# A change to a kernel

A Trainium2 kernel in Tile. Each change is traced through the code before it is run; then its result is given, and at the end why.

## The inputs

From the reference program:

~~~python
D_MODEL = 1024
BATCH = 1
SEQ = 2048
DEPTH = 1
CHUNK = 64
Q_BLOCK = 2 * CHUNK
HEAD_DIM = 64
MIX_WIDTH = D_MODEL
RWKV_WIDTH = MIX_WIDTH // 2
SB_WIDTH = MIX_WIDTH - RWKV_WIDTH
RWKV_HEADS = RWKV_WIDTH // HEAD_DIM
SB_HEADS = SB_WIDTH // HEAD_DIM
DECAY_LORA = 64
AAA_LORA = 64
GATE_LORA = 128
D_FF = 4 * D_MODEL
RMS_EPS = 1e-5
GN_EPS = 64e-5
RWKV_COLS = 3 * RWKV_WIDTH + DECAY_LORA + AAA_LORA + GATE_LORA
SB_COLS = 3 * SB_WIDTH
IN_COLS = RWKV_COLS + SB_COLS
kernel_name = "hybrid_rwkv7_stickbreak_block"
_first_inputs = setup_inputs
_narrow_inputs = setup_inputs
~~~

The reference program's inputs, by name, type and shape:

~~~text
x: float32 [1, 2048, 1024]
ln1_g: float32 [1, 1024]
w_in: float32 [1, 1024, 3328]
tok_mu: float32 [1, 1792]
w0: float32 [1, 512]
w_decay_up: float32 [1, 64, 512]
a0: float32 [1, 512]
w_aaa_up: float32 [1, 64, 512]
w_gate_up: float32 [1, 128, 512]
k_k: float32 [1, 512]
k_a: float32 [1, 512]
r_k: float32 [1, 8, 64]
gn_w: float32 [1, 512]
gn_b: float32 [1, 512]
sb_gain: float32 [1, 512]
w_out: float32 [1, 1024, 1024]
ln2_g: float32 [1, 1024]
w_up: float32 [1, 1024, 4096]
w_down: float32 [1, 4096, 1024]
lnf_g: float32 [1024]
~~~

## The kernel

This version passes the check below. Parts that the changes do not touch are left out, as marked.

~~~python
from contextlib import ExitStack
import numpy as np
import concourse.bass as bass
import concourse.tile as tile
from concourse import mybir
from concourse.masks import make_identity
F32 = mybir.dt.float32
F32R = mybir.dt.float32r
BF16 = mybir.dt.bfloat16
AF = mybir.ActivationFunctionType
ALU = mybir.AluOpType
PS = bass.MemoryType.PSUM
T, D, FF = 2048, 1024, 4096
def split_w(nc,pool,tag,src,shape,name,bufs=2,hi_eng='act',fbufs=None):
# ... lines 15 to 26 left out
def rstd_of(nc,pool,ssq,n,eps,consts,name,shape=[128,1],rt=""):
# ... lines 28 to 32 left out
def norm_T(nc,pool,psT,xt,gb,hT,tt,consts,name,tag='tr',bufs=1,inplace=False,jtag='junk',jbufs=1,xn=None):
# ... lines 34 to 36 left out
    nc.scalar.activation(junk,xt,AF.Square,accum_out=ssq)
    rs=rstd_of(nc,pool,ssq,D,1e-5,consts,name,rt='x')
    if inplace: xn=xt
    elif xn is None: xn=pool.tile([128,1024],F32,tag="xn",name="xn"+name,bufs=bufs)
# ... lines 41 to 48 left out
def stage3(tc,consts,x,ys,w_out,g2,w_up,w_down,gf,gnw,gnb,gaincol,out,x2d,VB=1):
    yd,vrd,bond,gd,sbd=ys
    nc=tc.nc; V=nc.vector; P=nc.gpsimd; A=nc.scalar; TE=nc.tensor
    with ExitStack() as ctx:
        rctx=ExitStack()
        rp=rctx.enter_context(tc.tile_pool(name="s3r",bufs=1,reuse_waits="tile",side="right"))
# ... lines 55 to 58 left out
        sp0=ctx.enter_context(tc.tile_pool(name="s3",bufs=1,reuse_waits="tile"))
        pp=ctx.enter_context(tc.tile_pool(name="p3",bufs=1,reuse_waits="tile",space=PS))
        hTs={}; accs={}
        def mixed(gt,sp,rp):
            n=f"{gt}"; rows=slice(128*gt,128*gt+128)
            yt=rp.tile([128,1024],F32,tag="yin",name="y3_"+n,bufs=2)
            vt=rp.tile([128,512],F32,tag="vin",name="v3_"+n,bufs=VB)
# ... lines 66 to 76 left out
            for k in (2,3,0,1):
                sq=rp.tile([128,4,64],F32,tag="gsq",name=f"gsq{n}{k}",bufs=1)
                A.activation(sq,y8[:,4*k:4*k+4],AF.Square)
                V.tensor_reduce(out=s[:,4*k:4*k+4],in_=sq,op=ALU.add,axis=mybir.AxisListType.X)
            P.tensor_scalar(s[:,0:8],s[:,0:8],1.0/64,64e-5,ALU.mult,ALU.add)
            P.tensor_scalar(s[:,8:16],s[:,8:16],1.0/64,1e-5,ALU.mult,ALU.add)
            P.tensor_tensor(out=s,in0=s,in1=consts['mhalf'][:,0:1].to_broadcast([128,16]),op=ALU.pow)
            V.tensor_tensor(out=y8,in0=y8,in1=per(s),op=ALU.mult)
            v8=vt.rearrange("p (h d) -> p h d",d=64)
            P.tensor_tensor(out=v8,in0=v8,in1=per(bo),op=ALU.mult)
            P.tensor_tensor(out=vt,in0=vt,in1=gnbb,op=ALU.add)
            P.tensor_tensor(out=yr,in0=yr,in1=gnwb,op=ALU.mult)
            V.tensor_tensor(out=yr,in0=yr,in1=vt,op=ALU.add)
# ... lines 90 to 96 stand in the diff
            yh=sp.tile([128,8,128],F32R,tag="yh",name=f"yh{gt}",bufs=2)
            yl=sp.tile([128,8,128],F32R,tag="yl",name=f"yl{gt}",bufs=2)
            for g in range(2):
                ps=pp.tile([128,4,128],F32,tag="tr",name=f"ytr{gt}{g}",bufs=2)
                for j in range(4):
                    TE.transpose(ps[:,j],yt[:,128*(4*g+j):128*(4*g+j+1)],consts['ident'])
                A.copy(yh[:,4*g:4*g+4],ps)
                V.tensor_tensor(out=yl[:,4*g:4*g+4],in0=ps,in1=yh[:,4*g:4*g+4].bitcast(F32),op=ALU.subtract)
            return yh,yl,xt
# ... lines 106 to 112 stand in the diff
                    V.tensor_tensor(out=dst[:,512*n:512*n+512],in0=ps,in1=xt[:,512*n:512*n+512],op=ALU.add)
                    if half and n: nc.sync.dma_start(out=x2d[128*tt:128*tt+128],in_=dst)
        g2b=sp0.tile([128,1024],F32,name="g2b"); nc.sync.dma_start(out=g2b,in_=g2.to_broadcast([128,1024]))
        def new_h(half,b):
            hTs[half,b]=[sp0.tile([128,8,512],F32R,tag=f"hT{b}{k}",name=f"hT{half}{b}{k}") for k in range(2)]
        def up(half,c,sp):
            gs=[]; ws=[]
            for f in range(2):
                ft=2*c+f
                gs.append([sp.tile([128,1024],F32R,tag=f"g{k}{f}",name=f"g{k}{half}{ft}",bufs=2) for k in "hl"])
                ws.append(split_w(nc,mw,"wu",w_up[ft],[128,8,128],f"wu{half}{ft}"))
            for f,b in ([(0,0),(1,0),(0,1),(1,1)] if c==0 else [(0,0),(0,1),(1,0),(1,1)]):
                wh,wl=ws[f]; gh,gl=gs[f]; n=f"{half}{2*c+f}{b}"; bl=slice(512*b,512*b+512)
                hT=hTs[half,b]
                ps=pp.tile([128,512],F32,tag="up",name="up"+n,bufs=3)
                for kt in range(8):
# ... lines 129 to 136 left out
        def down(half,c,gs,sp,after=None):
            ws=[split_w(nc,sp,"wd",w_down[128*(2*c+f):128*(2*c+f)+128],[128,1024],f"wd{half}{2*c+f}",hi_eng='dve') for f in range(2)]
            for tt in range(8):
                for n in range(2):
                    ps=pp.tile([128,512],F32,tag="dn",name=f"dn{half}{c}{tt}{n}",bufs=3)
                    for f in range(2):
                        gh,gl=gs[f]; wh,wl=ws[f]
                        mm3(nc,ps,gh[:,128*tt:128*tt+128],gl[:,128*tt:128*tt+128],wh[:,512*n:512*n+512],wl[:,512*n:512*n+512],f==0,f==1)
                    a=accs[half][tt][:,512*n:512*n+512]
                    V.tensor_tensor(out=a,in0=a,in1=ps,op=ALU.add)
                if after: after(tt)
        def final(half,tt,sp):
            a=accs[half][tt]
            o=sp.tile([128,1024],F32,tag="xn" if tt%2 or not half else "wdf",name=f"fo{half}{tt}",bufs=2)
            ssq=sp.tile([128,2],F32,tag="ssqf",name=f"fssq{half}{tt}",bufs=4)
            for n in range(2):
                sl=slice(512*n,512*n+512)
                A.activation(o[:,sl],a[:,sl],AF.Square,accum_out=ssq[:,n:n+1])
            rs=sp.tile([128,1],F32,tag="rsf",name=f"frs{half}{tt}",bufs=4)
# ... lines 156 to 162 stand in the diff
                    A.activation(o[:,sl],a[:,sl],AF.Copy,scale=rs)
                    P.tensor_tensor(out=o[:,sl],in0=o[:,sl],in1=gfb[:,sl],op=ALU.mult)
                else: V.scalar_tensor_tensor(out=o[:,sl],in0=a[:,sl],scalar=rs,in1=gfb[:,sl],op0=ALU.mult,op1=ALU.mult)
                nc.sync.dma_start(out=out[r0:r0+128,sl],in_=o[:,sl])
        accs[0]=[sp0.tile([128,1024],F32,tag=f"acc{i}",name=f"acc0_{i}") for i in range(8)]
        mw=ctx.enter_context(tc.tile_pool(name="s3u",bufs=1,reuse_waits="tile"))
        with tc.tile_pool(name="s3w",bufs=1,reuse_waits="tile") as wp:
            new_h(0,0)
            woh=[sp0.tile([128,8,512],F32R,tag=f"hT1{n}",name=f"wo{n}") for n in range(2)]
            wo=[[[woh[n][:,kt] for kt in range(8)] for n in range(2)],wol]
            for n,k in [(n,k) for n in range(2) for k in range(4)]:
# ... lines 174 to 200 left out
        gfb=ctx.enter_context(tc.tile_pool(name="s3g",bufs=1,reuse_waits="tile",side="right")).tile([128,1024],F32,name="gfb"); nc.sync.dma_start(out=gfb,in_=gf.to_broadcast([128,1024]))
        with tc.tile_pool(name="s3m",bufs=1,reuse_waits="tile") as mp:
            for c in range(16):
                gs=up(0,c,mp)
                if c==15:
                    for b in range(2):
                        new_h(1,b)
                        for tt in range(4):
                            xt=mp.tile([128,1024],F32,tag="xn",name=f"x2r{b}{tt}",bufs=2)
                            nc.sync.dma_start(out=xt,in_=x2d[128*(4*b+tt):128*(4*b+tt)+128])
                            norm_T(nc,mp,pp,xt,g2b,hTs[1,b],tt,consts,f"m1{b}{tt}",inplace=True)
                down(0,c,gs,mp,after=(lambda tt: final(0,tt,mp)) if c==15 else None)
            accs[1]=[sp0.tile([128,1024],F32,tag=f"acc{i}",name=f"acc1_{i}") for i in range(8)]
            for i in range(8): nc.sync.dma_start(out=accs[1][i],in_=x2d[128*i:128*i+128])
            for c in range(16):
                gs=up(1,c,mp)
                down(1,c,gs,mp,after=(lambda tt: final(1,tt,mp)) if c==15 else None)
def mk_consts(tc,cp):
    nc=tc.nc
    c={}
# ... lines 221 to 265 stand in the diff
                if c0>=2*u+2: continue
                tr=pt.tile([128,2,256],F32,tag="tr",name=f"tr{n}{kt}{u}",bufs=2)
                for h in range(2):
                    for i in range(c0,2*u+2):
                        ga,o=gas[i]
                        TE.transpose(tr[:,h,128*(i-2*u):128*(i-2*u)+128],ga[:,h,o+128*kt:o+128*kt+128],consts['ident'])
                th=sp.tile([128,2,256],F32,tag="th",name=f"th{n}{kt}{u}",bufs=g['TH'])
                q=slice(128*(c0-2*u),256); qq=slice(128*c0,256*u+256)
                cnt[1]+=1
                if cnt[1]%8 in g['DV']: V_.tensor_copy(out=th[:,:,q],in_=tr[:,:,q])
                else: A.copy(th[:,:,q],tr[:,:,q])
                for h in range(2):
                    TE.matmul(OT[64*h:64*h+64,qq],lhsT=V[:,kt,64*h:64*h+64],rhs=th[:,h,q],start=j==b and kt==0 and u==0,stop=j==0 and kt==3 and u==1,skip_group_check=True)
        def finish(b,hp,OT):
            n=f"{b}{hp}"
            ots=sp.tile([128,512],F32,tag="ots",name="ots"+n,bufs=2)
            V_.tensor_copy(out=ots,in_=OT)
            o=pt.tile([128,4,128],F32,tag="tr",name="o"+n,bufs=2)
            for i in range(4): TE.transpose(o[:,i],ots[:,128*i:128*i+128],consts['ident'])
            osb=sp.tile([128,4,128],F32,tag="osb",name="osb"+n,bufs=2)
            A.copy(osb,o)
            nc.sync.dma_start(out=sbd[512*b:512*b+512,128*hp:128*hp+128].rearrange("(i p) d -> p i d",i=4),in_=osb)
        late=[None]
        def step(new):
# ... lines 290 to 310 stand in the diff
    m=cp.tile([128,128],F32R,name="cmask"); c['cmask']=m
    nc.gpsimd.memset(m.bitcast(F32),0.0)
    nc.gpsimd.affine_select(m,m.bitcast(F32),pattern=[[-1,128]],base=0,channel_multiplier=1,compare_op=ALU.is_gt,fill=-1e30)
C_DEC=float(np.exp(-0.5))
def rw_consts(tc,cp,c,smalls,wd,wa):
    nc=tc.nc
    sm=cp.tile([128,34],F32,name="smalls"); nc.sync.dma_start(out=sm,in_=smalls[:,0:34])
    c['mu']=sm[:,0:14]
    c['omu']=cp.tile([128,14],F32,name="omu"); nc.vector.tensor_scalar(c['omu'],sm[:,0:14],-1.0,1.0,ALU.mult,ALU.add)
    hv=cp.tile([128,16],F32,name="halves"); nc.vector.tensor_scalar_mul(hv,sm[:,14:30],0.5)
    c['w0h']=hv[:,0:4]; c['a0h']=hv[:,4:8]; c['kkh']=hv[:,8:12]; c['kah']=hv[:,12:16]; c['kk']=sm[:,22:26]
    c['kar']=cp.tile([128,4],F32,name="kar"); nc.vector.tensor_scalar(c['kar'],hv[:,12:16],-1.0,1.0,ALU.mult,ALU.add)
    c['sel']=cp.tile([128,2],F32,name="sel"); nc.vector.memset(c['sel'],0.0)
    nc.vector.memset(c['sel'][0:64,0:1],1.0); nc.vector.memset(c['sel'][64:128,1:2],1.0)
    c['selrk']=cp.tile([128,4,2],F32,name="selrk")
    for pr in range(4): nc.vector.tensor_scalar_mul(c['selrk'][:,pr],c['sel'],sm[:,30+pr:31+pr])
# ... lines 327 to 341 left out
    c['last']=cp.tile([128,14],F32,name="last"); nc.vector.memset(c['last'],0.0)
def inproj_h(nc,sp,pp,w_in,ct,hT,name,bufs=3,fb=2,WB=(2,2,2),c_hp=None):
    ps=pp.tile([128,512],F32,tag="mm",name=f"ip{name}",bufs=bufs)
    for hv in range(2):
# ... lines 346 to 352 left out
        for k in range(4):
            kt=4*hv+k
            mm3(nc,ps,wh[:,k],wl[:,k],hT[0][:,kt],hT[1][:,kt],kt==0,kt==7)
    return ps
def sb_proj(nc,sp,pp,w_in,kd,qd,vd,b,hT,c,pairs,inproj,tb=3):
    for pr in pairs:
        n=f"{b}{pr}"
        for ct,dst in ((18,kd),(14,qd)):
            ps=inproj(nc,sp,pp,w_in,ct+pr,hT,f"s{ct}"+n,bufs=tb)
            t=sp.tile([128,512],F32,tag="stg",name=f"qk{ct}"+n,bufs=c["SB"])
            with c['hp']():
                if ct==18: nc.scalar.copy(t,ps)
                else: nc.vector.tensor_copy(out=t,in_=ps)
            nc.sync.dma_start(out=dst[pr][:,512*b:512*b+512],in_=t)
        ps=inproj(nc,sp,pp,w_in,22+pr,hT,"sv"+n,bufs=tb)
        vt=sp.tile([128,512],F32,tag="stg",name="vt"+n,bufs=c["SB"])
        with c['hp'](): nc.scalar.copy(vt,ps)
        ps=pp.tile([128,4,128],F32,tag="mm",name="vT"+n,bufs=tb)
        for tt in range(4):
            nc.tensor.transpose(ps[:,tt],vt[:,128*tt:128*tt+128],c['ident'])
# ... lines 373 to 387 stand in the diff
        def t256(tag,name,bufs=TB): return sp.tile([128,256],F32,tag=tag,name=name,bufs=bufs)
        def shifted(ct,hT,n,tag,bufs,halves=False):
            ps=inproj_h(nc,sp,pp,w_in,ct,hT,n,WB=WB,c_hp=hp)
            with hp():
              pm=sp.tile([128,513],F32,tag="pm",name="pm"+n,bufs=2)
              P.tensor_copy(out=pm[:,0:1],in_=c['last'][:,ct:ct+1])
              A.activation(pm[:,1:513],ps,AF.Copy,scale=c['mu'][:,ct:ct+1])
              P.tensor_copy(out=c['last'][:,ct:ct+1],in_=pm[:,512:513])
              r=[]
              w=256 if halves else 512
              for i in range(512//w):
                o=sp.tile([128,w],F32,tag=tag,name=f"{tag}{n}{i}",bufs=bufs)
                V.scalar_tensor_tensor(out=o,in0=ps[:,w*i:w*i+w],scalar=c['omu'][:,ct:ct+1],in1=pm[:,w*i:w*i+w],op0=ALU.mult,op1=ALU.add)
# ... lines 401 to 407 stand in the diff
            rs,ks,vs=(t[:,tk] for t in rkv)
            uv=pp.tile([128,2,256],F32,tag="t",name="u"+n,bufs=3); u=uv[:,0]; vt=uv[:,1].rearrange("p (c d) -> p c d",d=128)
            as_=pp.tile([128,264],F32,tag="t",name="a"+n,bufs=3); a=as_[:,0:256]; st=as_[:,256:264].rearrange("p (c j) -> p c j",j=2)
            TE.matmul(u,lhsT=c['wda'][0:64,128*pr:128*pr+128],rhs=LW[0:64,tk],start=True,stop=True)
            TE.matmul(a,lhsT=c['wda'][64:128,128*pr:128*pr+128],rhs=LW[64:128,tk],start=True,stop=True)
            sg=t256("sg","sg"+n); A.activation(sg,u,AF.Tanh,scale=0.5,bias=c['w0h'][:,pr:pr+1])
            V.tensor_scalar(sg,sg,0.5,0.5,ALU.mult,ALU.add)
            ta=t256("ta","ta"+n); A.activation(ta,a,AF.Tanh,scale=0.5,bias=c['a0h'][:,pr:pr+1])
            V.tensor_tensor_scan(sg,c['smask'],sg,0.0,ALU.mult,ALU.add)
            Dt=sp.tile([128,4,65],F32,tag="Dt",name="Dt"+n,bufs=TB)
            V.memset(Dt[:,:,0:1],1.0)
            A.activation(Dt[:,:,1:65],sg.rearrange("p (c t) -> p c t",t=64),AF.Exp,scale=-C_DEC)
            V.tensor_copy(out=DC[:,:,pr],in_=Dt[:,:,64])
            Di=sg; A.activation(Di,sg,AF.Exp,scale=C_DEC)
            sq=t256("sq","sq"+n,1); A.activation(sq,ks,AF.Square,scale=c['kk'][:,pr:pr+1])
            for ch in range(4):
                ab=64 if ch%2==0 else 0
                TE.matmul(st[ab:ab+64,ch],lhsT=sq[:,64*ch:64*ch+64],rhs=c['sel'],start=True,stop=True)
            for e in range(2):
                ab=64 if e==0 else 0
                V.tensor_scalar_max(rnb[ab:ab+64,e::2],st[ab:ab+64,e::2],1e-24)
                V.reciprocal(rnb[ab:ab+64,e::2],rnb[ab:ab+64,e::2])
            km=t256("km","km"+n); V.tensor_scalar(km,ta,c['kah'][:,pr:pr+1],c['kar'][:,pr:pr+1],ALU.mult,ALU.add)
# ... lines 431 to 437 stand in the diff
            V.tensor_tensor(out=AR[:,:,0:4:3],in0=v4(rs),in1=D4[:,:,:,1:65],op=ALU.mult)
            rk=rs; P.tensor_tensor(out=rk,in0=rs,in1=km,op=ALU.mult)
            V.scalar_tensor_tensor(out=AR[:,:,1:3],in0=v4(kkh),scalar=-2.0,in1=D4[:,:,:,0:64],op0=ALU.mult,op1=ALU.mult)
            V.tensor_tensor(out=BK[:,:,0:4:3],in0=v4(km),in1=v4(Di),op=ALU.mult)
# ... lines 442 to 450 stand in the diff
            rk,AR,BK,rnb=first
            bt=pp.tile([128,2,2],F32,tag="t",name="bt"+n,bufs=3)
# ... lines 453 to 459 stand in the diff
                    TE.matmul(p1[j][:,ch],lhsT=BK[64*j:64*j+64,ch//2,2*(ch%2):2*(ch%2)+2],rhs=AR[64*j:64*j+64,ch//2,2*(ch%2):2*(ch%2)+2],start=True,stop=True)
# ... lines 461 to 466 stand in the diff
                    ab=64 if e==0 else 0
                    for q in range(2):
                        o=ab+32*q
                        (P.tensor_copy if ASE=='p' else A.copy)(out=AS[o:o+32,cc],in_=P1[cc][o:o+32,e,:,o:o+32])
            nc.sync.dma_start(out=scr['A'][b][hf][pr].rearrange("c p t -> p c t"),in_=AS.rearrange("p c j t -> p (c j) t"))
            bsv=BK.rearrange("p c (e h) t -> p (c e) (h t)",e=2); BS=BK.rearrange("p c (e h) t -> p (c e) h t",e=2)
            P.tensor_tensor(out=bsv,in0=bsv,in1=DC[:,:,pr:pr+1].to_broadcast([128,4,128]),op=ALU.mult)
# ... lines 474 to 551 stand in the diff
            hT=[sp.tile([128,8,512],F32R,tag=f"hT{k}",name=f"hT{b}{k}",bufs=1) for k in range(2)]
            for tt in range(4):
                gt=4*b+tt; tk=slice(128*tt,128*tt+128); xs=[]
                ssq=sp.tile([128,2],F32,tag="ssq",name=f"ssq{gt}",bufs=4)
                for g in range(2):
                    xt=t512("rr" if tt<2 else "kk",f"x1_{gt}{g}",4); xs.append(xt)
                    with tc.high_priority(offset=6000 if gt==0 else 4000) if b==0 else ExitStack():
                        nc.sync.dma_start(out=xt,in_=x[128*gt:128*gt+128,512*g:512*g+512])
                    with tc.high_priority(offset=HH):
                        junk=sp.tile([128,512],BF16,tag="junk",name=f"junk{gt}{g}",bufs=1)
                        A.activation(junk,xt,AF.Square,accum_out=ssq[:,g:g+1])
                with tc.high_priority(offset=HH):
                    rs=sp.tile([128,1],F32,tag="rsx",name=f"rs{gt}",bufs=4)
                    P.tensor_tensor(out=rs,in0=ssq[:,0:1],in1=ssq[:,1:2],op=ALU.add)
                    P.tensor_scalar(rs,rs,1.0/D,1e-5,ALU.mult,ALU.add)
# ... lines 567 to 575 left out
        def lora(b,hT):
            LW=shifted(12,hT,f"w{b}","LW",LB)
            A.activation(LW[0:64],LW[0:64],AF.Tanh)
            return LW
        def pair(b,hT,pr):
            return (shifted(pr,hT,f"r{b}{pr}","rr",4),shifted(4+pr,hT,f"k{b}{pr}","kk",4),shifted(8+pr,hT,f"v{b}{pr}","vv",4))
        def gate(b,hT):
            GT=shifted(13,hT,f"g{b}","stg",SB)
            A.activation(GT,GT,AF.Tanh,scale=0.5)
            P.tensor_scalar(GT,GT,0.5,0.5,ALU.mult,ALU.add)
            wgs=t512("stg",f"wg{b}",SB); nc.sync.dma_start(out=wgs,in_=wg)
            for tt in range(4):
                g=pp.tile([128,512],F32,tag="mm",name=f"g{b}{tt}",bufs=3)
                TE.matmul(g,lhsT=GT[:,128*tt:128*tt+128],rhs=wgs,start=True,stop=True)
                gs=t512("stg",f"gs{b}{tt}",SB)
                A.copy(gs,g)
                nc.sync.dma_start(out=gd[512*b+128*tt:512*b+128*tt+128],in_=gs)
# ... lines 593 to 624 stand in the diff
    nc = tc.nc
    with ExitStack() as ctx:
        cp = ctx.enter_context(tc.tile_pool(name="c", bufs=1))
        dp = ctx.enter_context(tc.tile_pool(name="dr", bufs=1, space=bass.MemoryType.DRAM))
        c = mk_consts(tc, cp)
        dram = lambda name, shape: dp.tile(shape, F32, name=name)
        kd, qd = dram("kd", [4, 128, T]), dram("qd", [4, 128, T])
        vd = [dram(f"vd{h}", [128, 16, 128]) for h in range(4)]
        scr = {k: [[dram(f"scr{k}{b}{h}", [4, 4, 128, 32]) for h in range(2)] for b in range(4)] for k in "AX"}
        yd, vrd, gd, sbd = (dram(n, [T, 512]) for n in ("yd", "vrd", "gd", "sbd"))
        bond = dram("bond", [T, 8])
        x2d = dram("x2d", [T // 2, D])
# ... lines 637 to 646 stand in the diff
def by_column_tile(w):
    k, n = w.shape
    return np.ascontiguousarray(w.reshape(k // 128, 128, n // 128, 128).transpose(2, 1, 0, 3))
def kernel(**inputs):
    import concourse.bacc as bacc
    from concourse.bass_utils import run_bass_kernel_spmd
    i = {k: np.asarray(v) for k, v in inputs.items()}
    arrays = {
        "x": i["x"][0],
        "smalls": np.concatenate([columns(i[k]) for k in ("tok_mu", "w0", "a0", "k_k", "k_a", "r_k", "sb_gain")], axis=1),
        "w_in": by_column_tile(i["w_in"][0]),
        "wd": i["w_decay_up"][0],
        "wa": i["w_aaa_up"][0],
        "wg": i["w_gate_up"][0],
# ... lines 661 to 677 left out
~~~

## The check

Each version is built for the chip and then run in the instruction-level simulator with its race detector on. The run must end, and the outputs must be finite and agree with the reference within bounds. A version can fail by a data race, a semaphore race, a deadlock, NaN or inf, wrong values, a read of memory that it has not written, or a refusal by the build. The simulator fills memory that was never written with NaN and refuses most reads of bytes that still belong to an earlier tile. Tile gives a tile its slot at its first write; tiles of one tag take their slots in the order in which the code first writes them, while other ready work may be reordered; a deadlock over slots is found when the kernel is built.

## Change 1, to the kernel above

~~~diff
--- before.py
+++ after.py
@@ -90,7 +90,7 @@
             V.tensor_tensor(out=yr,in0=yr,in1=gt_,op=ALU.mult)
             return yt
         def prep(half,tt,sp,rp):
-            gt=half*8+tt
+            gt=8-half*8+tt
             yt=mixed(gt,sp,rp)
             xt=rp.tile([128,1024],F32,tag="xin",name=f"x3_{gt}",bufs=2)
             nc.sync.dma_start(out=xt,in_=x[128*gt:128*gt+128])
@@ -106,7 +106,7 @@
         def outproj(half,tiles,wo):
             for n in range(2):
                 for tt,(yh,yl,xt) in tiles:
-                    gt=half*8+tt; dst=xt if half else accs[0][tt]
+                    gt=8-half*8+tt; dst=xt if half else accs[0][tt]
                     ps=pp.tile([128,512],F32,tag="dn",name=f"op{gt}{n}",bufs=3)
                     for kt in range(8):
                         mm3(nc,ps,yh[:,kt],yl[:,kt],wo[0][n][kt],wo[1][:,kt,512*n:512*n+512],kt==0,kt==7)
@@ -156,7 +156,7 @@
             P.tensor_tensor(out=rs,in0=ssq[:,0:1],in1=ssq[:,1:2],op=ALU.add)
             P.tensor_scalar(rs,rs,1.0/D,1e-5,ALU.mult,ALU.add)
             P.tensor_tensor(out=rs,in0=rs,in1=consts['mhalf'],op=ALU.pow)
-            r0=1024*half+128*tt
+            r0=1024*(1-half)+128*tt
             for n in range(2):
                 sl=slice(512*n,512*n+512)
                 if n and tt<7:
@@ -221,45 +221,46 @@
     c['ident']=cp.tile([128,128],F32,name="ident"); make_identity(nc,c['ident'])
     c['mhalf']=cp.tile([128,1],F32,name="mhalf"); nc.gpsimd.memset(c['mhalf'],-0.5)
     return c
-def stage2(tc,consts,kd,qd,vd,sbd,cfg=None):
+def stage2(tc,consts,kd,qd,vd,sbd,rw,scr,vrd,yd,cfg=None):
     nc=tc.nc; V_=nc.vector; A=nc.scalar; P=nc.gpsimd; TE=nc.tensor
-    g=dict(GA=9,E=6,TH=4,QB=3,DV=(1,4,7))
+    g=dict(GA=8,E=6,TH=4,QB=2,DV=(1,4,7),KV=4,CB=3)
     g.update(cfg or {})
     with ExitStack() as ctx:
         sp=ctx.enter_context(tc.tile_pool(name="s2",bufs=1,reuse_waits="tile"))
         pz=ctx.enter_context(tc.tile_pool(name="p2z",bufs=1,reuse_waits="tile",space=PS))
         pp=ctx.enter_context(tc.tile_pool(name="p2",bufs=1,reuse_waits="tile",space=PS))
         pt=ctx.enter_context(tc.tile_pool(name="p2t",bufs=1,reuse_waits="tile",space=PS,side="right"))
+        pc=ctx.enter_context(tc.tile_pool(name="p2c",bufs=1,reuse_waits="tile",space=PS,side="right"))
         keeps=[sp.tile([128,2,513],F32,name=f"keep{i}") for i in range(2)]
         for k in keeps: P.memset(k[:,:,512:513],1.0)
-        pad=pp.tile([128,1],F32,name="pad"); V_.memset(pad,0.0)
-        kv={}; cnt=[0,0]
-        def load(hp,j):
-            K=sp.tile([128,512],F32,name=f"K{hp}{j}"); V=sp.tile([128,4,128],F32,name=f"V{hp}{j}")
+        cnt=[0,0]
+        def load(b,hp,j):
+            n=f"{b}{hp}{j}"
+            K=sp.tile([128,512],F32,tag="K",name="K"+n,bufs=g['KV']); V=sp.tile([128,4,128],F32,tag="V",name="V"+n,bufs=g['KV'])
             nc.sync.dma_start(out=K,in_=kd[hp][:,512*j:512*j+512])
             nc.sync.dma_start(out=V,in_=vd[hp][:,4*j:4*j+4])
-            kv[hp,j]=(K,V)
-        def front(b,hp,j,Q,carry,i):
-            n=f"{b}{hp}{j}"; K=kv[hp,j][0]
+            return K,V
+        def front(b,hp,j,Q,K,carry,i):
+            n=f"{b}{hp}{j}"
             W=128*(i+1) if j==b else 512; o=512-W
+            s=keeps[cnt[0]%2]; cnt[0]+=1
             z=pz.tile([128,2,512],F32,tag="z",name=f"z{n}{i}",bufs=2)
             for h in range(2):
                 TE.matmul(z[:,h,0:W],lhsT=Q[64*h:64*h+64,128*i:128*i+128],rhs=K[64*h:64*h+64,0:W],start=True,stop=j<b,skip_group_check=True)
             if j==b:
                 for h in range(2): TE.matmul(z[:,h,W-128:W],lhsT=consts['identr'],rhs=consts['cmask'],start=False,stop=True,skip_group_check=True)
-            s=keeps[cnt[0]%2]; cnt[0]+=1
             A.activation(s[:,:,o:512],z[:,:,0:W],AF.Sigmoid,scale=-0.125)
             ga=sp.tile([128,2,512],F32,tag="ga",name=f"ga{n}{i}",bufs=g['GA'])
             A.activation(ga[:,:,o:512],z[:,:,0:W],AF.Sigmoid,scale=0.125)
             E=sp.tile([128,2,513],F32,tag="E",name=f"E{n}{i}",bufs=g['E'])
             for h in range(2):
                 init=1.0 if j==b else carry[i][h]
-                V_.tensor_tensor_scan(E[:,h,o:513][:,::-1],s[:,h,o:513][:,::-1],pad.to_broadcast([128,W+1]),init,ALU.mult,ALU.bypass)
+                V_.tensor_tensor_scan(E[:,h,o:513][:,::-1],s[:,h,o:513][:,::-1],z[:,h,0:1].to_broadcast([128,W+1]),init,ALU.mult,ALU.bypass)
             P.tensor_tensor(out=ga[:,:,o:512],in0=ga[:,:,o:512],in1=E[:,:,o+1:513],op=ALU.mult)
             carry[i]=[E[:,h,o:o+1] for h in range(2)]
             return ga,o
-        def back(b,hp,j,gas,OT,kt):
-            n=f"{b}{hp}{j}"; V=kv[hp,j][1]
+        def back(b,hp,j,V,gas,OT,kt):
+            n=f"{b}{hp}{j}"
             i0=kt if j==b else 0; q0=128*i0
             for u in range(2):
                 c0=max(i0,2*u)
@@ -290,21 +291,84 @@
             prev,late[0]=late[0],new
             for i in range(4):
                 if new:
-                    b,hp,j,Q,carry,gas,st=new
-                    gas.append(front(b,hp,j,Q,carry,i))
+                    b,hp,j,Q,K,V,carry,gas,st=new
+                    gas.append(front(b,hp,j,Q,K,carry,i))
                 if prev:
-                    b,hp,j,Q,carry,gas,st=prev
+                    b,hp,j,Q,K,V,carry,gas,st=prev
                     if j==b and i==0: st.append(pp.tile([128,512],F32,tag="OT",name=f"OT{b}{hp}",bufs=1))
-                    back(b,hp,j,gas,st[0],i)
+                    back(b,hp,j,V,gas,st[0],i)
                     if j==0 and i==3: finish(b,hp,st[0])
-        for b in range(4):
-            for hp in range(4):
-                load(hp,b)
-                Q=sp.tile([128,512],F32,tag="Q",name=f"Q{b}{hp}",bufs=g['QB'])
-                nc.sync.dma_start(out=Q,in_=qd[hp][:,512*b:512*b+512])
-                carry=[None]*4; st=[]
-                for j in range(b,-1,-1): step((b,hp,j,Q,carry,[],st))
-        step(None)
+                yield
+        def attention():
+            for b in range(4):
+                for hp in range(4):
+                    Q=sp.tile([128,512],F32,tag="Q",name=f"Q{b}{hp}",bufs=g['QB'])
+                    nc.sync.dma_start(out=Q,in_=qd[hp][:,512*b:512*b+512])
+                    carry=[None]*4; st=[]
+                    for j in range(b,-1,-1): yield from step((b,hp,j,Q,*load(b,hp,j),carry,[],st))
+            yield from step(None)
+        S=sp.tile([128,4,128],F32,name="S"); V_.memset(S,0.0)
+        def fetch(b,hf,cc):
+            n=f"{b}{hf}{cc}"; r=rw[b][hf]; t0=512*b+256*hf+128*cc
+            AR=sp.tile([128,4,4,64],F32,tag="AR",name="ARc"+n,bufs=g['CB']); nc.sync.dma_start(out=AR.rearrange("p r e t -> p r (e t)"),in_=r["AR"][:,cc])
+            P1=sp.tile([128,4,2,2,128],F32,tag="P1",name="P1c"+n,bufs=g['CB']); nc.sync.dma_start(out=P1.rearrange("p r e j t -> p r (e j t)"),in_=r["P1"][:,cc])
+            BT=sp.tile([128,4,2,2,64],F32,tag="BT",name="BTc"+n,bufs=g['CB']); nc.sync.dma_start(out=BT.rearrange("p r e j t -> p r (e j t)"),in_=r["BT"][:,cc])
+            UV=sp.tile([128,2,8,64],F32,tag="UV",name="UVc"+n,bufs=g['CB'])
+            for e in range(2): nc.sync.dma_start(out=UV[64*e:64*e+64,e].rearrange("p h d -> p (h d)"),in_=vrd[t0+64*e:t0+64*e+64])
+            return AR,P1,BT,UV
+        def chain(b,hf,got,XT):
+            DC=consts['DC'][:,b,hf]
+            for ch in range(4):
+                n=f"{b}{hf}{ch}"; e=ch%2; cc=ch//2
+                ab=64 if e==0 else 0; vb=64-ab
+                cr=vb; ca=ab
+                if e==0:
+                    AR,P1,BT,UV=got[cc]
+                X=pc.tile([128,4,2,64],F32,tag="X",name="Xp"+n,bufs=1)
+                for r in range(4):
+                    TE.matmul(X[:,r],lhsT=AR[:,r,2*e:2*e+2],rhs=S[:,r],start=r==0,stop=False,skip_group_check=True)
+                for h in range(8):
+                    TE.matmul(X[ab:ab+64,h//2,h%2],lhsT=P1[vb:vb+64,h//2,e,h%2,ab:ab+64],rhs=UV[vb:vb+64,e,h],start=False,stop=False,skip_group_check=True)
+                SD=sp.tile([128,4,64],F32,tag="SD",name="SD"+n,bufs=1)
+                for j in range(2):
+                    P.tensor_tensor(out=SD[64*j:64*j+64],in0=S[64*j:64*j+64,:,64*j:64*j+64],in1=DC[64*j:64*j+64,ch].unsqueeze(2).to_broadcast([64,4,64]),op=ALU.mult)
+                R=sp.tile([128,8,64],F32,tag="R",name="R"+n,bufs=1)
+                X=X.rearrange("p r j d -> p (r j) d")
+                for q in range(2):
+                    o=ab+32*q
+                    if q:
+                        for h in range(8):
+                            TE.matmul(X[o:o+32,h],lhsT=P1[ab:ab+32,h//2,e,h%2,ca+32:ca+64],rhs=UV[ab:ab+32,e,h],start=False,stop=False,skip_group_check=True)
+                    V_.tensor_copy(out=R[o:o+32],in_=X[o:o+32])
+                    for h in range(8):
+                        TE.matmul(X[o:o+32,h],lhsT=XT[o:o+32,h//2,2*cc+h%2],rhs=R[o:o+32,h],start=True,stop=True,skip_group_check=True)
+                    A.copy(UV[o:o+32,e],X[o:o+32])
+                    yield
+                Sp=pt.tile([128,2,256],F32,tag="tr",name="Sp"+n,bufs=2)[:,0].rearrange("p (r d) -> p r d",d=64)
+                for h in range(8):
+                    j=h%2
+                    TE.matmul(Sp[64*j:64*j+64,h//2],lhsT=BT[:,h//2,e,j],rhs=UV[:,e,h],start=h<2,stop=True,skip_group_check=True)
+                for j in range(2):
+                    V_.tensor_tensor(out=S[64*j:64*j+64,:,64*j:64*j+64],in0=SD[64*j:64*j+64],in1=Sp[64*j:64*j+64],op=ALU.add)
+                yield
+                for h in range(8):
+                    TE.matmul(X[vb:vb+64,h],lhsT=P1[:,h//2,e,h%2,cr:cr+64],rhs=UV[:,e,h],start=False,stop=h==7,skip_group_check=True)
+                if e==0: ysb=sp.tile([128,8,64],F32,tag="ysb",name="ysb"+n,bufs=2)
+                A.copy(ysb[vb:vb+64],X[vb:vb+64])
+                if e:
+                    t0=512*b+256*hf+128*cc
+                    nc.sync.dma_start(out=yd[t0:t0+128],in_=ysb.rearrange("p h d -> p (h d)"))
+                yield
+        def recurrence():
+            for b in range(4):
+                for hf in range(2):
+                    XT=sp.tile([128,4,4,32],F32,tag="XT",name=f"XT{b}{hf}",bufs=2)
+                    nc.sync.dma_start(out=XT.rearrange("p r c t -> p (r c) t"),in_=scr['X'][b][hf].rearrange("r c p t -> p (r c) t"))
+                    yield from chain(b,hf,[fetch(b,hf,cc) for cc in range(2)],XT)
+        both=[attention(),recurrence()]
+        while both:
+            for gen in list(both):
+                if next(gen,0)==0: both.remove(gen)
 def sb_consts(tc,cp,c):
     nc=tc.nc
     c['identr']=cp.tile([128,128],F32R,name="identr"); nc.vector.tensor_copy(out=c['identr'],in_=c['ident'])
@@ -373,15 +437,11 @@
         t=sp.tile([128,4,128],F32,tag="stg",name="vs"+n,bufs=c["SB"])
         with c['hp'](): nc.vector.tensor_copy(out=t,in_=ps)
         nc.sync.dma_start(out=vd[pr][:,4*b:4*b+4],in_=t)
-def stage1(tc,c,x,w_in,kd,qd,vd,scr,yd,vrd,bond,gd,wg,g1,NH=8,NC=16,TB=1,WB=(2,2,2),SBP=(0,1,2,3),SB=5,LB=1,HP=800,ORD="0g1shxy",ORD3="01xsgy",HH=400,ASE='a',YB=1):
+def stage1(tc,c,x,w_in,kd,qd,vd,scr,rw,vrd,bond,gd,wg,g1,TB=2,WB=(4,3,3),SBP=(0,1,2,3),SB=5,LB=2,HP=800,ORD="0g1sh",ORD3="01sg",HH=400,ASE='a'):
     nc=tc.nc; V=nc.vector; A=nc.scalar; P=nc.gpsimd; TE=nc.tensor
-    with ExitStack() as late:
-        early=ExitStack()
-        pool=lambda st,name,**k: st.enter_context(tc.tile_pool(name=name,bufs=1,reuse_waits="tile",**k))
-        c1q=pool(late,"s1c1",side="right"); pc=pool(late,"p1c",space=PS,side="right")
-        cqs=[pool(early,"s1c0",side="right"),c1q]
-        sp=pool(early,"s1"); pp=pool(early,"p1",space=PS)
-        S=c1q.tile([128,4,128],F32,name="S"); V.memset(S,0.0)
+    with ExitStack() as ctx:
+        pool=lambda name,**k: ctx.enter_context(tc.tile_pool(name=name,bufs=1,reuse_waits="tile",**k))
+        sp=pool("s1"); pp=pool("p1",space=PS)
         hp=lambda: tc.high_priority(offset=HP) if HP else ExitStack()
         c['hp']=hp; c['SB']=SB
         def t512(tag,name,bufs=1,dt=F32): return sp.tile([128,512],dt,tag=tag,name=name,bufs=bufs)
@@ -401,7 +461,7 @@
                 r.append(o)
             return r if halves else r[0]
         ucnt=[0]
-        def unit(b,hf,pr,rkv,LW,UV,DC,bon):
+        def unit(b,hf,pr,rkv,LW,DC):
             n=f"{b}{hf}{pr}"
             rnb=c['rnb'][ucnt[0]%3]; ucnt[0]+=1
             tk=slice(256*hf,256*hf+256)
@@ -431,7 +491,7 @@
             V.tensor_tensor(out=km,in0=km,in1=ks,op=ALU.mult)
             kkh=ks; P.tensor_scalar(kkh,ks,c['kkh'][:,pr:pr+1],1.0,ALU.mult,ALU.mult)
             V.scalar_tensor_tensor(out=ta,in0=ta,scalar=1.0,in1=kkh,op0=ALU.add,op1=ALU.mult)
-            AR=cqs[hf].tile([128,2,4,64],F32,tag="AR",name="AR"+n,bufs=NH//2)
+            AR=sp.tile([128,2,4,64],F32,tag="AR",name="AR"+n,bufs=3)
             BK=sp.tile([128,2,4,64],F32,tag="BK",name="BK"+n,bufs=2)
             v4=lambda t: t.rearrange("p (c e t) -> p c e t",e=2,t=64)
             D4=Dt.rearrange("p (c e) t -> p c e t",e=2)
@@ -442,9 +502,11 @@
             P.tensor_tensor(out=BK[:,:,1:3],in0=v4(ta),in1=v4(Di),op=ALU.mult)
             for i in range(2):
                 TE.transpose(vt[:,i],vs[:,128*i:128*i+128],c['ident'])
-            for cc in range(2):
-                for e in range(2):
-                    A.copy(UV[cc][64*e:64*e+64,e,2*pr:2*pr+2],vt[64*e:64*e+64,cc])
+            vk=sp.tile([128,2,128],F32,tag="vk",name="vk"+n,bufs=2)
+            A.copy(vk,vt)
+            t0=512*b+256*hf
+            nc.sync.dma_start(out=vrd[t0:t0+256,128*pr:128*pr+128].rearrange("(c p) d -> p c d",c=2),in_=vk)
+            nc.sync.dma_start(out=rw[b][hf]["AR"][:,:,pr],in_=AR.rearrange("p c e t -> p c (e t)"))
             return rk,AR,BK,rnb
         def unit2(b,hf,pr,first,DC,bon):
             n=f"{b}{hf}{pr}"
@@ -453,7 +515,7 @@
             for i in range(2):
                 TE.matmul(bt[:,i],lhsT=rk[:,128*i:128*i+128],rhs=c['selrk'][:,pr],start=True,stop=True)
             A.copy(bon[:,:,2*pr:2*pr+2],bt)
-            P1=[cqs[hf].tile([128,2,2,128],F32,tag="P1",name=f"P1{n}{cc}",bufs=NC//2) for cc in range(2)]
+            P1=[sp.tile([128,2,2,128],F32,tag="P1",name=f"P1{n}{cc}",bufs=4) for cc in range(2)]
             p1=[pp.tile([128,4,128],F32,tag="t",name=f"p1{n}{j}",bufs=3) for j in range(2)]
             for ch in range(4):
                 for j in range(2):
@@ -461,6 +523,7 @@
             for ch in range(4):
                 for j in range(2):
                     V.scalar_tensor_tensor(out=P1[ch//2][:,ch%2,j],in0=p1[j][:,ch],scalar=rnb[:,ch,j:j+1],in1=c[f'pm{ch%2}'],op0=ALU.mult,op1=ALU.mult)
+            for cc in range(2): nc.sync.dma_start(out=rw[b][hf]["P1"][:,cc,pr],in_=P1[cc].rearrange("p e j t -> p (e j t)"))
             AS=sp.tile([128,2,2,32],F32,tag="AS",name="AS"+n,bufs=1)
             for cc in range(2):
                 for e in range(2):
@@ -474,78 +537,26 @@
             bk=pp.tile([128,4,128],F32,tag="t",name="bk"+n,bufs=3)
             for ch in range(4):
                 TE.transpose(bk[:,ch],BS[:,ch],c['ident'])
-            BT=[cqs[hf].tile([128,2,2,64],F32,tag="BT",name=f"BT{n}{cc}",bufs=NC//2) for cc in range(2)]
+            BT=[sp.tile([128,2,2,64],F32,tag="BT",name=f"BT{n}{cc}",bufs=4) for cc in range(2)]
             for cc in range(2):
                 V.tensor_tensor(out=BT[cc].rearrange("p c j d -> p (c j) d"),in0=bk[:,2*cc:2*cc+2].rearrange("p c (j d) -> p (c j) d",j=2),in1=rnb[:,2*cc:2*cc+2].rearrange("p c j -> p (c j)").unsqueeze(2).to_broadcast([128,4,64]),op=ALU.mult)
-            return AR,BT,P1
+                nc.sync.dma_start(out=rw[b][hf]["BT"][:,cc,pr],in_=BT[cc].rearrange("p c j d -> p (c j d)"))
         def solve(b,hf):
             n=f"{b}{hf}"
-            Am=cqs[0].tile([128,32,32],F32,tag="Am",name="Am"+n,bufs=1)
+            Am=sp.tile([128,32,32],F32,tag="Am",name="Am"+n,bufs=2)
             for k in range(2):
                 nc.sync.dma_start(out=Am[64*k:64*k+64],in_=scr['A'][b][hf].rearrange("r c (b i) t -> (r c b) i t",i=32))
-            X=cqs[0].tile([128,16,32],F32,tag="Xs",name="Xs"+n,bufs=1)
+            X=sp.tile([128,16,32],F32,tag="Xs",name="Xs"+n,bufs=2)
             P.memset(X,0.0)
             xf=X.rearrange("p j t -> p (j t)")
             for k in range(2): P.memset(xf[64*k:64*k+64,16*k:512:33],1.0)
-            tm=cqs[0].tile([128,16,32],F32,tag="tm",name="tm"+n,bufs=1)
+            tm=sp.tile([128,16,32],F32,tag="tm",name="tm"+n,bufs=1)
             for i in range(31):
                 m=min(i+1,16); sh=[128,m,31-i]
                 V.tensor_tensor(out=tm[:,0:m,i+1:],in0=Am[:,i,i+1:].unsqueeze(1).to_broadcast(sh),in1=X[:,0:m,i:i+1].to_broadcast(sh),op=ALU.mult)
                 V.tensor_tensor(out=X[:,0:m,i+1:],in0=X[:,0:m,i+1:],in1=tm[:,0:m,i+1:],op=ALU.add)
             for k in range(2):
                 nc.sync.dma_start(out=scr['X'][b][hf].rearrange("r c (b j) t -> (r c b) j t",j=32)[:,16*k:16*k+16],in_=X[64*k:64*k+64])
-            XT=c1q.tile([128,4,4,32],F32,tag="XT",name="XT"+n,bufs=2)
-            nc.sync.dma_start(out=XT.rearrange("p r c t -> p (r c) t"),in_=scr['X'][b][hf].rearrange("r c p t -> p (r c) t"))
-            return XT
-        def chain(b,hf,units,UV,XT,DC,bon):
-            for ch in range(4):
-                n=f"{b}{hf}{ch}"; e=ch%2; cc=ch//2
-                ab=64 if e==0 else 0; vb=64-ab
-                cr=vb; ca=ab
-                if e==0:
-                    W=pc.tile([128,8,64],F32,tag="ws",name="W"+n,bufs=1)
-                    for h in range(8):
-                        for e2 in range(2):
-                            a2=64-64*e2; v2=64-a2
-                            TE.matmul(W[a2:a2+64,h],lhsT=units[h//2][2][cc][v2:v2+64,e2,h%2,a2:a2+64],rhs=UV[cc][v2:v2+64,e2,h],start=True,stop=True)
-                    Ws=c1q.tile([128,8,64],F32,tag="Ws",name="Ws"+n,bufs=1)
-                    A.copy(Ws,W)
-                X=pc.tile([128,4,2,64],F32,tag="X",name="Xp"+n,bufs=1)
-                for r in range(4):
-                    TE.matmul(X[:,r],lhsT=units[r][0][:,cc,2*e:2*e+2],rhs=S[:,r],start=r==0,stop=False,skip_group_check=True)
-                SD=c1q.tile([128,4,64],F32,tag="SD",name="SD"+n,bufs=1)
-                for j in range(2):
-                    P.tensor_tensor(out=SD[64*j:64*j+64],in0=S[64*j:64*j+64,:,64*j:64*j+64],in1=DC[64*j:64*j+64,ch].unsqueeze(2).to_broadcast([64,4,64]),op=ALU.mult)
-                R=c1q.tile([128,8,64],F32,tag="R",name="R"+n,bufs=1)
-                X=X.rearrange("p r j d -> p (r j) d")
-                Up=pc.tile([128,8,64],F32,tag="ws",name="Up"+n,bufs=1)
-                for q in range(2):
-                    o=ab+32*q
-                    if q:
-                        for h in range(8):
-                            P1=units[h//2][2]
-                            TE.matmul(X[o:o+32,h],lhsT=P1[cc][ab:ab+32,e,h%2,ca+32:ca+64],rhs=UV[cc][ab:ab+32,e,h],start=False,stop=False,skip_group_check=True)
-                    V.tensor_tensor(out=R[o:o+32],in0=X[o:o+32],in1=Ws[o:o+32],op=ALU.add)
-                    for h in range(8):
-                        TE.matmul(Up[o:o+32,h],lhsT=XT[o:o+32,h//2,2*cc+h%2],rhs=R[o:o+32,h],start=True,stop=True,skip_group_check=True)
-                    A.copy(UV[cc][o:o+32,e],Up[o:o+32])
-                Sp=pc.tile([128,4,64],F32,tag="ws",name="Sp"+n,bufs=1)
-                for h in range(8):
-                    j=h%2; BT=units[h//2][1]
-                    TE.matmul(Sp[64*j:64*j+64,h//2],lhsT=BT[cc][:,e,j],rhs=UV[cc][:,e,h],start=h<2,stop=True,skip_group_check=True)
-                for j in range(2):
-                    V.tensor_tensor(out=S[64*j:64*j+64,:,64*j:64*j+64],in0=SD[64*j:64*j+64],in1=Sp[64*j:64*j+64],op=ALU.add)
-                for h in range(8):
-                    P1=units[h//2][2]
-                    TE.matmul(X[vb:vb+64,h],lhsT=P1[cc][:,e,h%2,cr:cr+64],rhs=UV[cc][:,e,h],start=False,stop=h==7,skip_group_check=True)
-                if e==0: ysb=c1q.tile([128,8,64],F32,tag="ysb",name="ysb"+n,bufs=YB)
-                A.copy(ysb[vb:vb+64],X[vb:vb+64])
-                if e:
-                    t0=512*b+256*hf+128*cc
-                    nc.sync.dma_start(out=yd[t0:t0+128],in_=ysb.rearrange("p h d -> p (h d)"))
-                    for k in range(2):
-                        nc.sync.dma_start(out=vrd[t0+64*k:t0+64*k+64],in_=UV[cc][64*k:64*k+64,k].rearrange("p h d -> p (h d)"))
-                    nc.sync.dma_start(out=bond[t0:t0+128],in_=bon[:,cc])
         g1b=sp.tile([128,1024],F32,name="g1b")
         with tc.high_priority(offset=5000): nc.sync.dma_start(out=g1b,in_=g1.to_broadcast([128,1024]))
         def make_h(b):
@@ -593,32 +604,27 @@
         sbp=lambda b,hT: sb_proj(nc,sp,pp,w_in,kd,qd,vd,b,hT,c,SBP,lambda *a,**k: inproj_h(*a,WB=WB,c_hp=hp,**k))
         sbpp=lambda b,hT,pr: sb_proj(nc,sp,pp,w_in,kd,qd,vd,b,hT,c,pr,lambda *a,**k: inproj_h(*a,WB=WB,c_hp=hp,**k))
         def half(b,hf,LW,rkv,hT=None):
-            DC=c1q.tile([128,4,4],F32,tag="DC",name=f"DC{b}{hf}",bufs=2)
-            bon=c1q.tile([128,2,8],F32,tag="bon",name=f"bon{b}{hf}",bufs=2)
-            UV=[cqs[hf].tile([128,2,8,64],F32,tag="UV",name=f"UV{b}{hf}{cc}",bufs=2) for cc in range(2)]
-            fs=[]; us=[]
+            DC=c['DC'][:,b,hf]
+            bon=sp.tile([128,2,8],F32,tag="bon",name=f"bon{b}{hf}",bufs=2)
+            fs=[]
             for pr in range(5):
                 if pr<4:
                     if hf==0: rkv.append(pair(b,hT,pr))
-                    fs.append(unit(b,hf,pr,rkv[pr],LW,UV,DC,bon))
-                if pr>0: us.append(unit2(b,hf,pr-1,fs[pr-1],DC,bon))
-            XT=solve(b,hf)
-            return lambda: chain(b,hf,us,UV,XT,DC,bon)
+                    fs.append(unit(b,hf,pr,rkv[pr],LW,DC))
+                if pr>0: unit2(b,hf,pr-1,fs[pr-1],DC,bon)
+            t0=512*b+256*hf
+            nc.sync.dma_start(out=bond[t0:t0+256].rearrange("(c p) h -> p c h",c=2),in_=bon)
+            solve(b,hf)
         nh=make_h(0)
         for b in range(4):
             hT=nh
             LW=lora(b,hT); rkv=[]; st={}
             def do(k):
-                if k=='0': st['c0']=half(b,0,LW,rkv,hT)
-                elif k=='1': st['c1']=half(b,1,LW,rkv)
+                if k=='0': half(b,0,LW,rkv,hT)
+                elif k=='1': half(b,1,LW,rkv)
                 elif k=='g': gate(b,hT)
                 elif k=='s': sbp(b,hT)
-                elif k in 'abcd': sbpp(b,hT,('abcd'.index(k),))
                 elif k=='h': st['h']=make_h(b+1) if b<3 else None
-                elif k=='x': st['c0']()
-                elif k=='y':
-                    if b==3: early.close()
-                    st['c1']()
             for k in (ORD if b<3 else ORD3): do(k)
             nh=st.get('h')
 def hybrid_block(tc, x, smalls, w_in, wd, wa, wg, g1, g2, gnw, gnb, w_out, w_up, w_down, gf, out):
@@ -637,10 +643,12 @@
         sb_consts(tc, cp, c)
         c["gain"] = cp.tile([128, 4], F32, name="gain")
         nc.sync.dma_start(out=c["gain"], in_=smalls[:, 34:38])
+        c["DC"] = cp.tile([128, 4, 2, 4, 4], F32, name="DC")
+        rw = [[{"AR": dram(f"ar{b}{h}", [128, 2, 4, 256]), "P1": dram(f"p1{b}{h}", [128, 2, 4, 512]), "BT": dram(f"bt{b}{h}", [128, 2, 4, 256])} for h in range(2)] for b in range(4)]
         with tc.tile_pool(name="c1", bufs=1, reuse_waits="tile") as c1:
             rw_consts(tc, c1, c, smalls, wd, wa)
-            stage1(tc, c, x, w_in, kd, qd, vd, scr, yd, vrd, bond, gd, wg, g1)
-        stage2(tc, c, kd, qd, vd, sbd)
+            stage1(tc, c, x, w_in, kd, qd, vd, scr, rw, vrd, bond, gd, wg, g1)
+        stage2(tc, c, kd, qd, vd, sbd, rw, scr, vrd, yd)
         stage3(tc, c, x, (yd, vrd, bond, gd, sbd), w_out, g2, w_up, w_down, gf, gnw, gnb, c["gain"], out, x2d)
 def columns(a):
     return np.asarray(a).reshape(-1, 128).T
~~~

### Trace

1. Hunks in order.
- `prep`, `outproj`, `final`: token tile becomes `gt=8-half*8+tt`, output row `r0=1024*(1-half)+128*tt`.
- `stage2` head: GA 9 to 8, QB 3 to 2, KV=4, CB=3; new PSUM pool `p2c`; PSUM tile `pad` removed; K and V become tagged tiles loaded per (b,hp,j).
- `front`: the second scan input becomes `z[:,h,0:1]` (PSUM) in place of `pad`.
- `back`: V passed as an argument.
- `step` becomes a generator; `attention`, `fetch`, `chain`, `recurrence` added and interleaved; tags AR, P1, BT, UV, XT, SD, R, ysb, S in `s2`; X in `p2c`; Sp under tag "tr".
- `stage1` head: pools reduced to `s1`, `p1`; TB 1 to 2, WB (2,2,2) to (4,3,3), LB 1 to 2.
- `unit`, `unit2`: AR, P1, BT, V go to DRAM (`rw`, `vrd`).
- `solve`: Am, Xs two buffers; XT load and old `chain` removed.
- `half`: DC is a slice of `c['DC']`; `bon` stored to `bond`.
- `hybrid_block`: `DC` and `rw` allocated.

2. Stage 3 halves. Half 0 now handles gt 8..15 into `accs[0]` and writes rows from r0=1024; half 1 handles gt 0..7, through `x2d[128*tt...]`, rows from r0=0. `x2d` is indexed by tt on both write and read. The three edits agree. Lines 174 to 200 are left out.

3. Stage 2 PSUM banks. z: [128,2,512] fp32 is 4 KiB, 2 banks, times 2 = 4. OT 1. "tr": 2 KiB times 2 = 2. X: 4·2·64·4 = 2048 B, 1. Total 8 of 8. Before, `pad` held the eighth bank. It fits exactly.

4. Stage 2 SBUF per partition, in KiB: keeps 8, K 8, V 8, ga 32, E 24, th 8, ots 4, osb 4, Q 4, S 2, AR 12, P1 24, BT 12, UV 12, XT 4, SD 1, R 2, ysb 4: about 173, plus under 3 of constants. Well below 208.
Stage 1: removed were AR 16, P1 32, BT 16, UV 16, Ws, R, S, SD, ysb, XT 13, total about 93. Added: AR 6, P1 8, BT 4, vk 2, Am +4, Xs +2, TB tags about +4, LW +2, DC 0.5: about 33. The WB growth sits in left-out lines 346 to 352; the printed `wh[:,k]`, k<4, suggests tiles near 2 KiB, so four more slots stay far under the 60 KiB freed.

5. Scan operand. One tensor input is in PSUM, `s` is in SBUF, so the one-PSUM-input rule holds. `z[:,h,0:1]` is written by the first matmul (W≥128). Finite? For j==b, i=0, W=128, column 0 receives `cmask`, -1e30 on some rows: large but finite, and op1 is `ALU.bypass`, so the value does not enter E. ScalarE also reads z; Tile serialises two engines on one bank within a tile. The z slot is now released after the scan, which needs an E slot; E of six calls earlier was last read as `carry` two calls ago. No cycle.

6. K/V slots. `attention` loads K,V for `new`; `step(new)` runs `front` on it and `back` on `prev`. Two V tiles are live of four. Q with two buffers: Q(b,hp) is last read in its last `front`. ga with 8: at position i the live set is four of prev plus i+1 new, at most 8. Slot of ga(new,0) belonged to ga(prev-prev,0), whose `back` ran in the previous step. Closed at exactly 8.

7. Can "tr" deadlock with Sp? Sp is written by eight matmuls and read by two adds with no yield between; its inputs (UV, BT, SD) come from earlier lines. Each tr tile of `back` and `finish` is likewise consumed inside one segment. Every slot wait points at earlier code.
fetch with CB=3: half 0 takes slots 0,1; half 1 takes slot 2, then slot 0, released by chain ch 0,1 of half 0. Each `fetch` is traced after the previous `chain` is exhausted. No cycle.

8. DRAM layouts. `rw["AR"][:,:,pr]` is [128,2,256], written from (c, e t); read `[:,cc]` is [128,4,256] into (r, e t). `AR[:,r,2e:2e+2]` equals the old `units[r][0][:,cc,2e:2e+2]`. P1: [128,512] per (cc,pr), all (e,j) written by the four ch × two j operations before the DMA. BT likewise, 256 wide. `vrd` gets vt rows t0+128c+p, columns 128pr; old `vrd` stored UV[64k:64k+64,k], the same values, since for e=0 V sits in partitions 0..63 and for e=1 in 64..127. AR slots: written 0,3 and 1,2, complete before its DMA; `unit2` only reads AR. AR bufs=3 with two live. `DC[:,:,pr]` is written for all b, hf, pr in stage 1; `bon` all eight columns by four `unit2` calls.

9. Written-bits of X, ch=0 (ab=64, vb=0). `start=r==0` clears the bank on all four quadrants; r=1..3 overwrite their columns and set bits. The eight new matmuls with `start=False` add W on partitions 64..127: the same lhsT and rhs as the old W for e2=e, so X now holds the old `X+Ws`.
q=0, o=64: R copies X[64:96]. Then `start=True` for each h writes X[64:96,h]. The Trainium skill, "PSUM — Partial Sum Buffer", states that such a matmul clears bits, not data, over the bank for the quadrants written only. Quadrant 2 is cleared eight times; data of earlier h stays and `A.copy` reads it.
q=1, o=96: quadrant 3 bits are intact, so the P1 term accumulates. Then the same overwrite on quadrant 3.
Final matmuls to X[0:64] with `start=False`: quadrants 0,1 were never cleared after r=0, so they add to AR·S. For e=1 (ab=0, vb=64) the mirror holds: quadrants 0,1 are cleared, 2,3 accumulate.

10. Row tiles in one bank. X now gets matmuls with operand rows 0..127 (AR), vb..vb+63 (W), ab..ab+31 (P1), o..o+31 (XT). The Trainium skill, "PSUM — Partial Sum Buffer", warns that two writes from different row tiles of one tiling mode into one bank × quadrant collide. ch=0, adjacent groups:
- AR (128 rows) then W (rows 0..63) into quadrants 2,3: different modes, and the 128-row tile covers the W rows.
- W then XT q=0: `V_.tensor_copy(out=R...,in_=X...)` waits on W, and XT reads R.
- XT q=0 (rows 64..95) then P1 q=1 (rows 64..95): `A.copy(UV...)` lies between, P1 reads that UV.
- P1 q=1 (rows 64..95) then XT q=1 (rows 96..127), both quadrant 3: different row tiles, separated by the R copy, which reads the first and feeds the second.
- Final group reads UV copied out after XT q=1.
Every pair of distinct row tiles has a data dependency between them.

11. UV reads. For e: the DMA writes UV[64e:64e+64,e], the vb rows. The ab rows come from two `A.copy` calls, q=0,1. P1 q=1 reads UV[ab:ab+32,e], written at q=0. Sp and the final group read all 128 partitions after both. Sp: h=0,1 start on partitions 0..63 and 64..127, columns 0..255 of a one-bank tile; later h overwrite cleared columns. ysb: e=0 writes rows 0..63, e=1 rows 64..127, then the DMA. S off-diagonal blocks come from the memset.

12. Generators. A bare `yield` returns None, and `None==0` is false; removal happens only on exhaustion. Attention yields 164 times, the recurrence 8·4·4=128. Removed blocks held no explicit waits; the DRAM tiles come from `dp.tile`, so Tile tracks their readers.

13. Weighing. No certain fault appears. The riskiest new access is the reuse of the X bank for the XT matmuls, closed by `V_.tensor_copy(out=R[o:o+32],in_=X[o:o+32])` and by the per-quadrant clearing. Residual risk: stage 1 space under the unseen WB lines, and the mixed-mode AR/W pair. A pass is expected.

Verdict before the run: it passes the check (chance of passing: 77 in 100).

### Result

The version passed the check. It also gave the right result on a Trainium2 chip.

## Why change 1 passed

A near version failed with a data race:

~~~text
PsumBankConflict: PSUM bank conflict (core 0): PE WRITE(z00000_8732) and the earlier PE WRITE(z00000_8732) both use PSUM bank 0, partitions 0-31, and nothing orders them: the earlier instruction is PE instruction #3409 and engine PE is only synchronized with PE instructions through #3408. PSUM collision: two Tensor Engine matmuls from different row tiles (stationary operands at SBUF partitions 0 and 64, tiling mode 64x128) write the same PSUM bank quadrant (partitions 0-127 and 0-127) without ordering. The PE array runs different row tiles of one tiling mode concurrently; on trn2 this is NRT error 1004 (PSUM_COLLISION) at 4 or more fp32 columns per matmul and silently wrong sums at 1-2 colum [cut]
~~~

From that version to this one (the hunks that bear on the fault; 3 others are left out):

~~~diff
--- before.py
+++ after.py
@@ -234,5 +234,4 @@
         keeps=[sp.tile([128,2,513],F32,name=f"keep{i}") for i in range(2)]
         for k in keeps: P.memset(k[:,:,512:513],1.0)
-        pad=pp.tile([128,1],F32,name="pad"); V_.memset(pad,0.0)
         cnt=[0,0]
         def load(b,hp,j):
@@ -246,18 +245,16 @@
             W=128*(i+1) if j==b else 512; o=512-W
             s=keeps[cnt[0]%2]; cnt[0]+=1
+            z=pz.tile([128,2,512],F32,tag="z",name=f"z{n}{i}",bufs=2)
+            for h in range(2):
+                TE.matmul(z[:,h,0:W],lhsT=Q[64*h:64*h+64,128*i:128*i+128],rhs=K[64*h:64*h+64,0:W],start=True,stop=j<b,skip_group_check=True)
+            if j==b:
+                for h in range(2): TE.matmul(z[:,h,W-128:W],lhsT=consts['identr'],rhs=consts['cmask'],start=False,stop=True,skip_group_check=True)
+            A.activation(s[:,:,o:512],z[:,:,0:W],AF.Sigmoid,scale=-0.125)
             ga=sp.tile([128,2,512],F32,tag="ga",name=f"ga{n}{i}",bufs=g['GA'])
-            for c0 in range(0,W,256):
-                w=min(256,W-c0); last=j==b and c0+w==W
-                z=pz.tile([128,2,256],F32,tag="z",name=f"z{n}{i}{c0}",bufs=2)
-                for h in range(2):
-                    TE.matmul(z[:,h,0:w],lhsT=Q[64*h:64*h+64,128*i:128*i+128],rhs=K[64*h:64*h+64,c0:c0+w],start=h==0,stop=not last and h==1,skip_group_check=True)
-                if last:
-                    for h in range(2): TE.matmul(z[:,h,w-128:w],lhsT=consts['identr'],rhs=consts['cmask'],start=False,stop=h==1,skip_group_check=True)
-                A.activation(s[:,:,o+c0:o+c0+w],z[:,:,0:w],AF.Sigmoid,scale=-0.125)
-                A.activation(ga[:,:,o+c0:o+c0+w],z[:,:,0:w],AF.Sigmoid,scale=0.125)
+            A.activation(ga[:,:,o:512],z[:,:,0:W],AF.Sigmoid,scale=0.125)
             E=sp.tile([128,2,513],F32,tag="E",name=f"E{n}{i}",bufs=g['E'])
             for h in range(2):
                 init=1.0 if j==b else carry[i][h]
-                V_.tensor_tensor_scan(E[:,h,o:513][:,::-1],s[:,h,o:513][:,::-1],pad.to_broadcast([128,W+1]),init,ALU.mult,ALU.bypass)
+                V_.tensor_tensor_scan(E[:,h,o:513][:,::-1],s[:,h,o:513][:,::-1],z[:,h,0:1].to_broadcast([128,W+1]),init,ALU.mult,ALU.bypass)
             P.tensor_tensor(out=ga[:,:,o:512],in0=ga[:,:,o:512],in1=E[:,:,o+1:513],op=ALU.mult)
             carry[i]=[E[:,h,o:o+1] for h in range(2)]
~~~

The tightest place was the stage 2 PSUM budget. Moving `chain` beside attention needs a bank for X, while z (4), OT (1), "tr" (2) and `pad` (1) already took all 8. This version drops `pad`, feeds the scan `z[:,h,0:1]` under `ALU.bypass`, folds W and Up into X and puts Sp under "tr": 4+1+2+1 = 8.

That leaves `z=pz.tile([128,2,512],...)` at full size. Each `z[:,h]` is 512 fp32, one whole bank, so the matmuls with `lhsT=Q[64*h:64*h+64,...]`, row tiles at partitions 0 and 64, write different banks. The passing kernel is protected by the same shape.

The near version kept `pad` and shrank z to `[128,2,256]`, one bank a tile. Both heads then wrote one bank, back to back. The message names this pair: two PE writes of `z00000_8732`, stationary operands at partitions 0 and 64, mode 64x128, #3409 unordered.

The rule comes from the message and from the Trainium skill, "PSUM — Partial Sum Buffer": different row tiles of one tiling mode may not write one bank quadrant unordered; on trn2 it gives error 1004 at four or more columns.

Inside X, `V_.tensor_copy(out=R[o:o+32],in_=X[o:o+32])` orders the P1 and XT row tiles. The simulator and a chip run agree; no chip run of the near version is shown.

The trace in hindsight. The forecast was right. Steps 3, 9 and 10 decided it: 8 of 8 banks, per-quadrant clearing in X, and the R copy between row tiles. The row-tile rule was never applied to z, where the near version broke; step 3 only counted its banks.

Step 4 holds on recount. "Ws, R, S, SD, ysb, XT 13" is 2+2+2+1+2+4 = 13, and the stage 2 sum is 8+8+8+32+24+8+4+4+4+2+12+24+12+12+4+1+2+4 = 173. The last sentence of step 10 says too much: no data dependency through another engine lies between the AR and the W matmuls, which are of different tiling modes and have queue order only; step 13 names that pair as a risk.

Steps 2 and 4 rested on left-out lines (stage 3 calls, WB tile sizes). The result settles stage 1 space and the AR/W pair.

To carry over. When PSUM tiles are resized or merged to free a bank, list every pair of matmuls whose stationary operands start at different partitions in one tiling mode, and check that they write different banks or quadrants, or that a wait, an explicit drain or a data dependency through another engine lies between them.
